# A change to a kernel

A Trainium2 kernel in Tile for eight cores. Each change is traced through the code before it is run; then its result is given, and at the end why.

## The reference

~~~python
import math
import jax, jax.numpy as jnp
from jax import lax
import numpy as np
D_MODEL = 1024
BATCH = 1
SEQ = 1024
DEPTH = 1
CHUNK = 64
D_MIX = D_MODEL
POOL_W = D_MIX // 2
POOL_WINDOWS = (2, 4, 8, 16)
N_POOL = len(POOL_WINDOWS)
POOL_GROUP = POOL_W // N_POOL
ATT_W = D_MIX - POOL_W
N_HEADS = 8
HEAD_DIM = ATT_W // N_HEADS
LEFT_CHUNKS = 8
BAND = (LEFT_CHUNKS + 1) * CHUNK
MAX_REL = 128
N_REL = 2 * MAX_REL + 1
D_FF = 2816
CONV_K = 3
PLE_DIM = 256
IN_COLS = POOL_W + 3 * ATT_W
EPS = 1e-6
kernel_name = "hybrid_pool_chunkattn_convffn_ple"
def rmsnorm(x, g):
    xf = x.astype(jnp.float32)
    y = xf * lax.rsqrt(jnp.mean(xf * xf, axis=-1, keepdims=True) + EPS)
    return (y * g.astype(jnp.float32)).astype(x.dtype)
def pool_mixer(u, w, b, scale):
    B, S, _ = u.shape
    ug = u.reshape(B, S, N_POOL, POOL_GROUP).astype(jnp.float32)
    cs = jnp.cumsum(ug, axis=1)
    cs = jnp.concatenate([jnp.zeros_like(cs[:, :1]), cs], axis=1)
    t = jnp.arange(S)
    pooled = []
    for gi, win in enumerate(POOL_WINDOWS):
        start = jnp.maximum(t + 1 - win, 0)
        cnt = (t + 1 - start).astype(jnp.float32)
        s = cs[:, t + 1, gi] - cs[:, start, gi]
        pooled.append(s / cnt[None, :, None])
    y = (jnp.stack(pooled, axis=2) - ug).astype(u.dtype)
    y = jnp.einsum('bsgc,gcd->bsgd', y, w) + b.reshape(N_POOL, POOL_GROUP)
    return y.reshape(B, S, POOL_W) * scale
def _rel_index():
    i = np.arange(CHUNK)[:, None]
    j = np.arange(BAND)[None, :]
    dist = i + LEFT_CHUNKS * CHUNK - j
    return (np.clip(dist, -MAX_REL, MAX_REL) + MAX_REL).astype(np.int32)
def chunk_attention(q, k, v, rel_bias):
    B, S, H, Dh = q.shape
    nc = S // CHUNK
    pad = LEFT_CHUNKS * CHUNK
    kp = jnp.pad(k, ((0, 0), (pad, 0), (0, 0), (0, 0)))
    vp = jnp.pad(v, ((0, 0), (pad, 0), (0, 0), (0, 0)))
    bias = rel_bias.astype(jnp.float32)[:, _rel_index()]
    qc = q.reshape(B, nc, CHUNK, H, Dh).transpose(1, 0, 2, 3, 4)
    scale = 1.0 / math.sqrt(Dh)
    band_pos = jnp.arange(BAND)
    def one_chunk(args):
        c, qb = args
        kb = lax.dynamic_slice_in_dim(kp, c * CHUNK, BAND, axis=1)
        vb = lax.dynamic_slice_in_dim(vp, c * CHUNK, BAND, axis=1)
        s = jnp.einsum('bqhd,bkhd->bhqk', qb, kb).astype(jnp.float32) * scale + bias
        valid = band_pos + c * CHUNK >= pad
        s = jnp.where(valid[None, None, None, :], s, -jnp.inf)
        pr = jax.nn.softmax(s, axis=-1).astype(vb.dtype)
        return jnp.einsum('bhqk,bkhd->bqhd', pr, vb)
    out = lax.map(one_chunk, (jnp.arange(nc), qc))
    return out.transpose(1, 0, 2, 3, 4).reshape(B, S, H * Dh)
def causal_dwconv(h, w, b):
    S = h.shape[1]
    hp = jnp.pad(h, ((0, 0), (CONV_K - 1, 0), (0, 0)))
    y = hp[:, 0:S] * w[0]
    for kk in range(1, CONV_K):
        y = y + hp[:, kk:kk + S] * w[kk]
    return y + b
def setup_float32(seed: int = 0) -> dict:
    key = jax.random.key(0)
    ks = jax.random.split(key, 20)
    f32 = jnp.float32
    nrm = lambda k, shape, s: (jax.random.normal(k, shape, f32) * s).astype(f32)
    return {
        "x": nrm(ks[0], (BATCH, SEQ, D_MODEL), 1.0),
        "p": nrm(ks[1], (DEPTH, BATCH, SEQ, PLE_DIM), 1.0),
        "norm_mix_g": 1.0 + nrm(ks[2], (DEPTH, D_MODEL), 0.02),
        "w_in": nrm(ks[3], (DEPTH, D_MODEL, IN_COLS), D_MODEL ** -0.5),
        "pool_w": nrm(ks[4], (DEPTH, N_POOL, POOL_GROUP, POOL_GROUP), POOL_GROUP ** -0.5),
        "pool_b": nrm(ks[5], (DEPTH, POOL_W), 0.01),
        "pool_scale": 1.0 + nrm(ks[6], (DEPTH, POOL_W), 0.1),
        "rel_bias": nrm(ks[7], (DEPTH, N_HEADS, N_REL), 0.5),
        "w_out": nrm(ks[8], (DEPTH, D_MIX, D_MODEL), 0.5 * D_MIX ** -0.5),
        "norm_ffn_g": 1.0 + nrm(ks[9], (DEPTH, D_MODEL), 0.02),
        "w_up": nrm(ks[10], (DEPTH, D_MODEL, 2 * D_FF), D_MODEL ** -0.5),
        "conv_w": nrm(ks[11], (DEPTH, CONV_K, D_FF), CONV_K ** -0.5),
        "conv_b": nrm(ks[12], (DEPTH, D_FF), 0.01),
        "w_down": nrm(ks[13], (DEPTH, D_FF, D_MODEL), 0.5 * D_FF ** -0.5),
        "norm_ple_g": 1.0 + nrm(ks[14], (DEPTH, D_MODEL), 0.02),
        "w_ple_gate": nrm(ks[15], (DEPTH, D_MODEL, D_MODEL), D_MODEL ** -0.5),
        "b_ple_gate": nrm(ks[16], (DEPTH, D_MODEL), 0.01),
        "w_ple": nrm(ks[17], (DEPTH, PLE_DIM, D_MODEL), 0.5 * PLE_DIM ** -0.5),
        "final_g": 1.0 + nrm(ks[18], (D_MODEL,), 0.02),
    }
def reference_float32(x, p, norm_mix_g, w_in, pool_w, pool_b, pool_scale, rel_bias, w_out,
              norm_ffn_g, w_up, conv_w, conv_b, w_down, norm_ple_g, w_ple_gate,
              b_ple_gate, w_ple, final_g):
    B, S, _ = x.shape
    h = x
    for i in range(DEPTH):
        hn = rmsnorm(h, norm_mix_g[i])
        z = hn @ w_in[i]
        u = z[..., :POOL_W]
        q, k, v = jnp.split(z[..., POOL_W:], 3, axis=-1)
        q = q.reshape(B, S, N_HEADS, HEAD_DIM)
        k = k.reshape(B, S, N_HEADS, HEAD_DIM)
        v = v.reshape(B, S, N_HEADS, HEAD_DIM)
        a = pool_mixer(u, pool_w[i], pool_b[i], pool_scale[i])
        o = chunk_attention(q, k, v, rel_bias[i])
        h = h + jnp.concatenate([a, o], axis=-1) @ w_out[i]
        hn = rmsnorm(h, norm_ffn_g[i])
        up = hn @ w_up[i]
        gt, val = up[..., :D_FF], up[..., D_FF:]
        gt = causal_dwconv(gt, conv_w[i], conv_b[i])
        h = h + (jax.nn.gelu(gt, approximate=False) * val) @ w_down[i]
        hn = rmsnorm(h, norm_ple_g[i])
        gate = jax.nn.sigmoid(hn @ w_ple_gate[i] + b_ple_gate[i])
        h = h + gate * (p[i] @ w_ple[i])
    return rmsnorm(h, final_g)
_drawn_inputs = setup_float32
def setup_float32(seed=0):
    import zlib
    import numpy as np
    out = dict(_drawn_inputs(seed))
    spreads = {}
    factors = {'norm_mix_g': 8.0,
     'pool_b': 42.288,
     'rel_bias': 3.711,
     'norm_ffn_g': 6.795,
     'conv_b': 39.396,
     'norm_ple_g': 64.0,
     'b_ple_gate': 64.0,
     'final_g': 8.423,
     'p': 2.801,
     'w_ple_gate': 4.211,
     'w_ple': 2.81}
    for name, (base, spread) in spreads.items():
        noise = np.random.default_rng([zlib.crc32(name.encode()), seed]).standard_normal(out[name].shape)
        drawn = base * np.exp(spread * noise) if base else spread * noise
        out[name] = __import__('jax').numpy.asarray(drawn.astype(out[name].dtype))
    for name, factor in factors.items():
        out[name] = (out[name] * factor).astype(out[name].dtype)
    return out
def setup_inputs():
    return {k: jnp.asarray(v).astype(jnp.bfloat16) for k, v in setup_float32(0).items()}
def reference(**inputs):
    out = reference_float32(**{k: v.astype(jnp.float32) for k, v in inputs.items()})
    return jax.tree.map(lambda v: v.astype(jnp.bfloat16), out)
~~~

## The kernel

This version passes the check below.

~~~python
import numpy as np
import ml_dtypes
import concourse.bass as bass
import concourse.tile as tile
from concourse import mybir
BF = mybir.dt.bfloat16
FP = mybir.dt.float16
F32 = mybir.dt.float32
I32 = mybir.dt.int32
ACT = mybir.ActivationFunctionType
ALU = mybir.AluOpType
AX = mybir.AxisListType
EPS = 1e-6
SYNC = mybir.DependencyInfo(mybir.DependencyClass.Sync, mybir.DependencyReason.DATA)
NEG = -1e30
WINDOWS = (2, 4, 8, 16)
def input_shard_spec():
    c8 = ("core_a", "core_b", "hbm")
    return {
        "rel_bias": (None, c8, None),
        "conv_w": (None, None, c8),
        "conv_b": (None, c8),
    }
def _pool_tables():
    tab = np.zeros((8, 128, 3, 128), np.float32)
    tp = np.arange(128)[:, None]
    t = np.arange(128)[None, :]
    for r in range(8):
        win = WINDOWS[r // 2]
        inside = (tp <= t) & (tp > t - win)
        eye = (tp == t).astype(np.float32)
        tab[r, :, 0] = inside / win - eye
        tab[r, :, 1] = ((tp - 128) > t - win) / win
        tab[r, :, 2] = inside / np.minimum(t + 1, win) - eye
    return tab.reshape(8, 128, 384).astype(ml_dtypes.bfloat16)
def _consts():
    c = np.zeros((128, 3, 128), np.float32)
    c[:, 0] = np.eye(128)
    c[:, 1] = np.eye(128)[::-1]
    c[:, 2] = 1.0
    return c.reshape(128, 384).astype(ml_dtypes.bfloat16)
def _aug():
    a = np.zeros((4, 1024), np.float32)
    half = (np.arange(1024) % 128) >= 64
    a[0] = 1.0
    a[1] = np.where(half, -60000.0, 0.0)
    a[2] = 1.0
    a[3] = np.where(half, 0.0, 60000.0)
    return a.astype(np.float16)
def kernel(tc, ins, outs):
    nc = tc.nc
    out = outs[0]
    tab_d = nc.inline_tensor(_pool_tables(), name="pool_tab")
    const_d = nc.inline_tensor(_consts(), name="const_tab")
    aug_d = nc.inline_tensor(_aug(), name="aug_tab")
    ext_d = nc.dram_tensor("ext_bias", [1, 512], BF)
    pid = nc.sync.partition_id()
    me = bass.ds(pid, 1)
    pid2 = nc.scalar.partition_id()
    DMA = nc.sync.dma_start
    DMA2 = nc.scalar.dma_start
    DMA3 = nc.gpsimd.dma_start
    with (
        tc.sbuf_pool(name="sb", bufs=1) as sb,
        tc.sbuf_pool(name="w2", bufs=2) as w2,
        tc.psum_pool(name="pp", bufs=1) as pp,
    ):
        n_ps = [0]
        def ps(shape, dt=F32):
            n_ps[0] += 1
            return pp.tile(shape, dt, name=f"ps{n_ps[0]}", tag="ps", bufs=4)
        def psS(shape, dt=F32):
            n_ps[0] += 1
            return pp.tile(shape, dt, name=f"psS{n_ps[0]}", tag="S", bufs=2)
        big = sb.tile([128, 8192], BF, name="big")
        bigxv = big[:].bitcast(FP).rearrange("p (h k r i) -> p h k r i", h=2, r=8, k=8)
        bigv = big[:].rearrange("p (h k r i) -> p h k r i", h=2, r=8, k=8)
        xnTo = sb.tile([128, 2, 8, 64], FP, name="xnTo")
        msend = [sb.tile([128, 8, 64], BF, name=f"msend{h}") for h in range(2)]
        mrecv = [sb.tile([128, 8, 64], BF, name=f"mrecv{h}") for h in range(2)]
        hn = [sb.tile([128, 8, 64], BF, name=f"hn{h}") for h in range(2)]
        gsend = [[sb.tile([128, 8, 64], BF, name=f"gsend{h}{j}") for j in range(3)] for h in range(2)]
        grecv = [[sb.tile([128, 8, 64], BF, name=f"grecv{h}{j}") for j in range(3)] for h in range(2)]
        otok = sb.tile([128, 1024], BF, name="otok")
        FN = (128, 128, 96)
        shared = [big[:]] + [m[:] for m in mrecv] + [g[:] for hh in grecv for g in hh]
        with (
            tc.collective(replica_groups=[list(range(8))], shared_outs=shared, sems=20) as cc,
            tc.manual_schedule(),
        ):
            sems = list(cc.sems)
            si = 0
            def after(dma, ins):
                tc.add_manual_dep(dma.ins, ins.ins.name, SYNC, reason="load_order")
                return dma
            def send_all(dst, src, pat):
                nonlocal si
                n = cc.remote_dma_broadcast_einops(dst, src, remote_sem=sems[si], repeat=pat)
                cc.wait_inc(sems[si], n, acquire=[dst])
                si += 1
            def a2a(dst, src):
                nonlocal si
                n = cc.remote_dma_broadcast_einops(dst, src, remote_sem=sems[si], rearrange="R p S i -> S p R i")
                cc.wait_inc(sems[si], n, acquire=[dst])
                si += 1
            def rsqrt(dst, src, x, t):
                nc.vector.tensor_scalar(x, src, 1.0 / 1024, EPS, ALU.mult, ALU.add)
                nc.vector.tensor_scalar(dst.bitcast(I32), x.bitcast(I32), -0.5, float(0x5F3759DF), ALU.mult, ALU.add)
                for _ in range(2):
                    nc.vector.scalar_tensor_tensor(t, dst, -0.5, dst, ALU.mult, ALU.mult)
                    nc.vector.tensor_tensor(t, t, x, ALU.mult)
                    nc.vector.scalar_tensor_tensor(dst, t, 1.5, dst, ALU.add, ALU.mult)
            C3 = 0.375**0.5
            def rsqrt3(dst, src, x, t):
                nc.vector.tensor_scalar(x, src, 1.0 / 1024, EPS, ALU.mult, ALU.add)
                nc.vector.tensor_scalar(dst.bitcast(I32), x.bitcast(I32), -0.5, float(0x5F3759DF), ALU.mult, ALU.add)
                nc.vector.scalar_tensor_tensor(t, dst, C3, dst, ALU.mult, ALU.mult)
                nc.vector.tensor_tensor(t, t, x, ALU.mult)
                nc.vector.scalar_tensor_tensor(t, t, -10.0 / 3.0 * C3, t, ALU.add, ALU.mult)
                nc.vector.scalar_tensor_tensor(dst, t, 1.875, dst, ALU.add, ALU.mult)
            def bc(col, n=64):
                return col.unsqueeze(2).to_broadcast([128, col.shape[-1], n])
            warm = sb.tile([128, 2], F32, name="warm")
            nc.vector.memset(warm[:], 0.0)
            wz = w2.tile([128, 640], BF, name="wz", tag="PT")
            nc.vector.memset(wz[:], 0.0)
            nc.scalar.activation(warm[:, 0:1], warm[:, 1:2], ACT.Exp)
            def warm_pe(n):
                z = ps([128, 512])
                for _ in range(n):
                    nc.tensor.matmul(z[:], lhsT=wz[:, 0:128], rhs=wz[:, 0:512], start=True, stop=True)
            cst = sb.tile([128, 384], BF, name="cst")
            DMA2(cst[:], const_d[:])
            ident, anti, ones = cst[:, 0:128], cst[:, 128:256], cst[:, 256:384]
            x_own = sb.tile([128, 1024], BF, name="x_own")
            xv = ins["x"][0].rearrange("(h r t) d -> h r t d", h=2, r=8)
            DMA(x_own[0:64, :], xv[0, me].rearrange("o t d -> (o t) d"))
            DMA2(x_own[64:128, :], xv[1, bass.ds(pid2, 1)].rearrange("o t d -> (o t) d"))
            prm = sb.tile([8, 128], BF, name="prm")
            DMA2(prm[:], ins["norm_mix_g"].rearrange("o (k c) -> (o k) c", c=128))
            prmb = sb.tile([8, 128], BF, name="prmb")
            DMA2(prmb[0:4, :], ins["pool_b"].rearrange("o (k c) -> (o k) c", c=128))
            DMA2(prmb[4:8, :], ins["pool_scale"].rearrange("o (k c) -> (o k) c", c=128))
            DMA2(ext_d[0:1, 0:128], ins["rel_bias"][0, :, 129:257])
            rb = ins["rel_bias"][0, :, 256:257]
            DMA2(ext_d[0:1, 128:256].unsqueeze(2), bass.AP(tensor=rb.tensor, offset=rb.offset, ap=[[1, 1], [0, 128], [1, 1]]))
            prmc = sb.tile([32, 128], BF, name="prmc")
            cvr = sb.tile([4, 352], BF, name="cvr")
            wqk = sb.tile([128, 8, 128], BF, name="wqk")
            wvu = sb.tile([128, 8, 128], BF, name="wvu")
            wi = ins["w_in"][0].rearrange("(k p) c -> p k c", p=128)
            def load_in(dst, base, eng=DMA, p=pid):
                return eng(dst, wi[:, :, bass.ds(p * 64 + base, 64)])
            load_in(wqk[:, :, 0:64], 512)
            pw = sb.tile([128, 4, 128], BF, name="pw")
            DMA(pw[:], ins["pool_w"][0].rearrange("g c d -> c g d"))
            woa = sb.tile([128, 4, 1024], BF, name="woa", tag="w8a")
            wov = ins["w_out"][0, 0:512].rearrange("(g p) d -> p g d", p=128)
            DMA(woa[:, 0:2], wov[:, 0:2])
            DMA(woa[:, 2:4], wov[:, 2:4])
            load_in(wqk[:, :, 64:128], 1024)
            ltab = sb.tile([128, 3, 128], BF, name="ltab")
            H = sb.tile([128, 2, 128], BF, name="H")
            hsrc = ext_d[0:1, 0:256]
            DMA(H[:, 0, :], bass.AP(tensor=hsrc.tensor, offset=0, ap=[[1, 128], [1, 128]]))
            rsrc = ins["rel_bias"][0, :, 1:2]
            DMA(H[:, 1, :], bass.AP(tensor=rsrc.tensor, offset=rsrc.offset, ap=[[1, 128], [1, 128]]))
            QT = sb.tile([128, 1024], FP, name="QT")
            KTn = sb.tile([128, 1024], FP, name="KTn")
            KTf = sb.tile([128, 1024], FP, name="KTf", tag="ktf")
            sc = sb.tile([128, 1], BF, name="sc")
            gts = sb.tile([128, 3, 1032], BF, name="gts")
            nc.gpsimd.memset(sc[:], 1.0)
            nc.gpsimd.memset(QT[64:128, :], 0.0)
            nc.gpsimd.memset(KTf[64:128, :], 0.0)
            DMA3(QT[64:66, :], aug_d[0:2, :])
            DMA3(KTf[64:66, :], aug_d[2:4, :])
            DMA3(sc[64:65, 0:1], ins["rel_bias"][0, :, 256:257])
            nc.gpsimd.memset(KTn[64:128, :], 0.0)
            nc.gpsimd.memset(gts[:, :, 0:8], 0.0)
            warm_pe(12)
            sqx = w2.tile([128, 1024], BF, name="sqx", tag="ct")
            ss = sb.tile([128, 2], F32, name="ss")
            nc.scalar.activation(sqx[:, 0:512], x_own[:, 0:512], ACT.Square, accum_out=ss[:, 0:1])
            nc.vector.scalar_tensor_tensor(sqx[:, 512:1024], x_own[:, 512:1024], 1.0, x_own[:, 512:1024], ALU.mult, ALU.mult, accum_out=ss[:, 1:2])
            rst1 = sb.tile([128, 1], F32, name="rst1")
            rsx1 = sb.tile([128, 1], F32, name="rsx1")
            rstd1 = sb.tile([128, 1], F32, name="rstd1")
            rstt1 = sb.tile([128, 1], F32, name="rstt1")
            nc.vector.tensor_tensor(rst1[:], ss[:, 0:1], ss[:, 1:2], ALU.add)
            identf = sb.tile([128, 128], FP, name="identf")
            nc.vector.tensor_copy(identf[:], ident)
            rsqrt(rstd1[:], rst1[:], rsx1[:], rstt1[:])
            xT = psS([128, 8, 128], BF)
            for k in range(8):
                nc.tensor.transpose(xT[:, k, :], x_own[:, 128 * k : 128 * k + 128], ident)
            prmT = sb.tile([128, 64], F32, name="prmT")
            tpg = ps([128, 64], BF)
            nc.tensor.transpose(tpg[:, 0:8], prm[:], ident[0:8, 0:8])
            nc.scalar.copy(prmT[:, 0:8], tpg[:, 0:8])
            gmix, pb, psc = prmT[:, 0:8], prmT[:, 8:12], prmT[:, 12:16]
            gffn, gple, gfin = prmT[:, 16:24], prmT[:, 24:32], prmT[:, 32:40]
            tpp = ps([128, 4, 128], BF)
            for g in range(4):
                nc.tensor.transpose(tpp[:, g, :], pw[:, g, :], ident)
            warm_pe(2)
            xn = sb.tile([128, 1024], FP, name="xn")
            tx = []
            for q in range(2):
                if q == 0:
                    nc.vector.tensor_scalar(xn[:, 0:512], x_own[:, 0:512], rstd1[:, 0:1], None, ALU.mult)
                else:
                    nc.scalar.activation(xn[:, 512:1024], x_own[:, 512:1024], ACT.Copy, scale=rstd1[:, 0:1])
                tp = ps([128, 4, 128], FP)
                tx.append(tp)
                for k in range(4):
                    nc.tensor.transpose(tp[:, k, :], xn[:, 128 * (4 * q + k) : 128 * (4 * q + k) + 128], identf[:])
            def gather_xn(h):
                ws = []
                for q in range(2):
                    ws += [0]
                    ws[q] = nc.vector.tensor_tensor(xnTo[:, h, 4 * q : 4 * q + 4, :], tx[q][:, :, 64 * h : 64 * h + 64], bc(gmix[:, 4 * q : 4 * q + 4]), ALU.mult)
                send_all(bigxv[:, h], xnTo[:, h], "R p k i -> S p k R i")
                return ws[h]
            tpq = psS([128, 64], BF)
            nc.tensor.transpose(tpq[:, 0:8], prmb[:], ident[0:8, 0:8])
            nc.scalar.copy(prmT[:, 8:16], tpq[:, 0:8])
            w = gather_xn(0)
            after(load_in(wvu[:, :, 0:64], 0), w)
            after(load_in(wvu[:, :, 64:128], 1536, DMA2, pid2), w)
            DMA(ltab[:].rearrange("p a b -> p (a b)"), tab_d[me].rearrange("o p f -> (o p) f"))
            bs = sb.tile([128, 4], BF, name="bs")
            nc.vector.tensor_tensor(bs[:], pb, psc, ALU.mult)
            pwT = sb.tile([128, 4, 128], BF, name="pwT")
            nc.vector.tensor_tensor(pwT[:], tpp[:], bc(psc, 128), ALU.mult)
            w = gather_xn(1)
            wtmp = sb.tile([128, 4, 1024], BF, name="wtmp", tag="w8b")
            Wc = sb.tile([128, 8, 1024], BF, name="Wc")
            after(DMA(Wc[64:128], ins["w_out"][0, 512:1024].rearrange("(r p) d -> p r d", p=64)), w)
            Wcv = Wc[:].rearrange("p (g s) d -> p g s d", s=2)
            for g in range(4):
                for e in range(2):
                    pm = ps([128, 512])
                    nc.tensor.matmul(pm[:], lhsT=pwT[:, g, :], rhs=woa[:, g, 512 * e : 512 * e + 512], start=True, stop=True)
                    if e == 0:
                        nc.scalar.copy(wtmp[:, g, 0:512], pm[:])
                    else:
                        nc.vector.tensor_copy(wtmp[:, g, 512:1024], pm[:])
            pc = ps([128, 8])
            for o in range(8):
                for g in range(4):
                    nc.tensor.matmul(pc[:, o : o + 1], lhsT=woa[:, g, 128 * o : 128 * o + 128], rhs=bs[:, g : g + 1], start=(g == 0), stop=(g == 3))
            cbias = sb.tile([128, 8], F32, name="cbias")
            nc.vector.tensor_copy(cbias[:], pc[:])
            DMA(Wcv[0:64, :, 0, :], wtmp[0:64])
            DMA(Wcv[0:64, :, 1, :], wtmp[64:128])
            nc.gpsimd.memset(H[0:64, 1, 0:64], NEG)
            nc.vector.tensor_scalar(QT[64:66, :], QT[64:66, :], sc[64:66, 0:1], None, ALU.mult)
            xTc = sb.tile([128, 2, 8, 64], F32, name="xTc")
            for h in range(2):
                nc.vector.tensor_tensor(xTc[:, h], xT[:, :, 64 * h : 64 * h + 64], bc(cbias[:]), ALU.add)
            vu = sb.tile([128, 8, 128], BF, name="vu")
            def project_qk(h):
                pq = ps([128, 512])
                for k in range(8):
                    nc.tensor.matmul(pq[:], lhsT=wqk[:, k, :], rhs=bigxv[:, h, k], start=(k == 0), stop=(k == 7))
                cols = slice(512 * h, 512 * h + 512)
                nc.vector.tensor_scalar(QT[0:64, cols], pq[0:64, :], 0.125, None, ALU.mult)
                nc.scalar.copy(KTn[0:64, cols], pq[64:128, :])
                nc.gpsimd.tensor_copy(KTf[0:64, cols], KTn[0:64, cols])
            def project_vu(h):
                pvu = ps([128, 4, 128])
                for t in range(4):
                    for k in range(8):
                        nc.tensor.matmul(pvu[:, t, :], lhsT=bigxv[:, h, k, 2 * t : 2 * t + 2, :].rearrange("p r i -> p (r i)"), rhs=wvu[:, k, :], start=(k == 0), stop=(k == 7))
                nc.vector.tensor_copy(vu[:, 4 * h : 4 * h + 4, :], pvu[:])
            st = [dict() for _ in range(8)]
            def scores(t):
                b0 = max(0, 4 - t)
                q = slice(128 * t, 128 * t + 128)
                S = psS([128, 1024])
                st[t].update(S=S, b0=b0, n=640 - 128 * b0)
                for b in range(b0, 5):
                    kb = t - 4 + b
                    ks = slice(128 * kb, 128 * kb + 128)
                    o = S[:, 128 * b : 128 * b + 128]
                    if b == 0:
                        nc.tensor.matmul(o, lhsT=QT[:, q], rhs=KTf[:, ks], start=True, stop=True)
                    elif b < 3:
                        nc.tensor.matmul(o, lhsT=QT[0:65, q], rhs=KTf[0:65, ks], start=True, stop=True)
                    else:
                        nc.tensor.matmul(o, lhsT=QT[:, q], rhs=KTn[:, ks], start=True, stop=False)
                        nc.tensor.matmul(o, lhsT=H[:, b - 3, :], rhs=anti, start=False, stop=True)
            def soft_exp(t):
                d = st[t]
                Sv = d["S"][:, 128 * d["b0"] : 640]
                nm = w2.tile([128, 1], F32, name="nm", tag="nm", bufs=3)
                nc.vector.tensor_reduce(nm[:], Sv, AX.X, ALU.max, negate=True)
                d["P"] = w2.tile([128, 640], BF, name="P", tag="P", bufs=3)
                d["sm"] = w2.tile([128, 1], F32, name="sm", tag="sm", bufs=3)
                nc.scalar.activation(d["P"][:, : d["n"]], Sv, ACT.Exp, bias=nm[:, 0:1], accum_out=d["sm"][:, 0:1])
            def soft_norm(t):
                d = st[t]
                rs = w2.tile([128, 1], F32, name="rs", tag="rs")
                nc.vector.reciprocal(rs[:], d["sm"][:])
                nc.vector.tensor_scalar(d["P"][:, : d["n"]], d["P"][:, : d["n"]], rs[:, 0:1], None, ALU.mult)
            def flip(t):
                d = st[t]
                n = d["n"]
                pt = ps([128, 640], BF)
                PT = w2.tile([128, 640], BF, name="PT", tag="PT")
                d["PT"] = PT
                for b in range(n // 128):
                    nc.tensor.transpose(pt[:, 128 * b : 128 * b + 128], d["P"][:, 128 * b : 128 * b + 128], ident)
                d["cp"] = (pt, PT, n)
            def flip_copy(t):
                pt, PT, n = st[t]["cp"]
                if t % 2 == 0 or t == 7:
                    nc.scalar.copy(PT[:, :n], pt[:, :n])
                else:
                    nc.vector.tensor_copy(PT[:, :n], pt[:, :n])
            def values(t):
                d = st[t]
                nb = d["n"] // 128
                po = ps([128, 128])
                d["po"] = po
                nc.tensor.matmul(po[0:64, :], lhsT=vu[:, t, 0:64], rhs=ltab[:, 2 if t == 0 else 0, :], start=True, stop=(t == 0))
                if t > 0:
                    nc.tensor.matmul(po[0:64, :], lhsT=vu[:, t - 1, 0:64], rhs=ltab[:, 1, :], start=False, stop=True)
                for b in range(nb):
                    nc.tensor.matmul(po[64:128, :], lhsT=vu[:, t - nb + 1 + b, 64:128], rhs=d["PT"][:, 128 * b : 128 * b + 128], start=(b == 0), stop=(b == nb - 1))
            def values_out(t):
                h, tt = divmod(t, 4)
                return nc.vector.tensor_copy(msend[h][:, 2 * tt : 2 * tt + 2, :].rearrange("p s i -> p (s i)"), st[t]["po"][:])
            mx = [dict(), dict()]
            def mix_mm(h, os):
                if "pm" not in mx[h]:
                    mx[h]["pm"] = ps([128, 8, 64])
                pm = mx[h]["pm"]
                for o in os:
                    for r in range(8):
                        nc.tensor.matmul(pm[:, o, :], lhsT=Wc[:, r, 128 * o : 128 * o + 128], rhs=mrecv[h][:, r, :], start=(r == 0), stop=(r == 7))
            def mix_a(h):
                hr = sb.tile([128, 8, 64], F32, name=f"hr{h}")
                mx[h]["hr"] = hr
                nc.vector.tensor_tensor(hr[:], mx[h]["pm"][:], xTc[:, h], ALU.add)
                sq = w2.tile([128, 8, 64], BF, name="sq", tag="sq")
                mx[h]["sq"] = sq
                nc.scalar.activation(sq[:], hr[:], ACT.Square)
                hg = w2.tile([128, 8, 64], F32, name="hg", tag="th", bufs=1)
                mx[h]["hg"] = hg
                nc.vector.tensor_tensor(hg[:], hr[:], bc(gffn), ALU.mult)
            def mix_b(h):
                pn = ps([128, 64])
                for k in range(8):
                    nc.tensor.matmul(pn[:], lhsT=ones, rhs=mx[h]["sq"][:, k, :], start=(k == 0), stop=(k == 7))
                x = w2.tile([128, 64], F32, name="rsx", tag="rsx")
                t = w2.tile([128, 64], F32, name="rst", tag="rst")
                rstd = w2.tile([128, 64], F32, name="rstd", tag="rstd")
                rsqrt3(rstd[:], pn[:], x[:], t[:])
                nc.vector.tensor_tensor(hn[h][:], mx[h]["hg"][:], rstd[:].unsqueeze(1).to_broadcast([128, 8, 64]), ALU.mult)
                send_all(bigv[:, h], hn[h][:], "R p k i -> S p k R i")
            wple = sb.tile([128, 2, 1024], BF, name="wple")
            p_own = sb.tile([128, 256], BF, name="p_own")
            pT = sb.tile([128, 2, 128], BF, name="pT")
            pl = sb.tile([128, 2, 8, 64], F32, name="pl")
            def ple_t():
                tp = ps([128, 2, 128], BF)
                for k in range(2):
                    nc.tensor.transpose(tp[:, k, :], p_own[:, 128 * k : 128 * k + 128], ident)
                nc.vector.tensor_copy(pT[:], tp[:])
            def ple_mm(h):
                pm = ps([128, 8, 64])
                for o in range(8):
                    for k in range(2):
                        nc.tensor.matmul(pm[:, o, :], lhsT=wple[:, k, 128 * o : 128 * o + 128], rhs=pT[:, k, 64 * h : 64 * h + 64], start=(k == 0), stop=(k == 1))
                nc.scalar.mul(pl[:, h], pm[:], 0.5)
            wg = sb.tile([128, 8, 352], BF, name="wg")
            wv = sb.tile([128, 8, 352], BF, name="wv")
            wu = ins["w_up"][0].rearrange("(k p) f -> p k f", p=128)
            wd = sb.tile([128, 8, 3, 1024], BF, name="wd")
            wds = ins["w_down"][0].rearrange("(r f) d -> f r d", r=8)
            wpg = [None, None]
            pv = ins["p"][0, 0].rearrange("(h r t) d -> h r t d", h=2, r=8)
            def load_up():
                for h in range(2):
                    DMA(p_own[64 * h : 64 * h + 64, :], pv[h, me].rearrange("o t d -> (o t) d"))
                DMA(wple[:], ins["w_ple"][0].rearrange("(k p) d -> p k d", p=128))
                DMA(wg[:], wu[:, :, bass.ds(pid * 352, 352)])
                DMA(wv[:], wu[:, :, bass.ds(pid * 352 + 2816, 352)])
            def load_wd(i, ins_):
                j, rr = divmod(i, 2)
                after(DMA(wd[0 : FN[j], 4 * rr : 4 * rr + 4, j, :], wds[128 * j : 128 * j + FN[j], 4 * rr : 4 * rr + 4, :]), ins_)
            def load_gate(i, ins_):
                wpg[i] = sb.tile([128, 4, 1024], BF, name=f"wpg{i}", tag=("w8a", "w8b")[i])
                after(DMA(wpg[i][:], ins["w_ple_gate"][0, 512 * i : 512 * i + 512].rearrange("(k p) d -> p k d", p=128)), ins_)
            project_qk(0)
            scores(0)
            project_vu(0)
            scores(1)
            soft_exp(0)
            soft_exp(1)
            scores(2)
            soft_norm(0)
            tpr = ps([128, 64], BF)
            cvT = sb.tile([128, 3, 4], F32, name="cvT")
            tpc = ps([128, 3, 4], BF)
            load_up()
            for i, n in enumerate(["norm_ffn_g", "norm_ple_g"]):
                DMA2(prmc[8 * i : 8 * i + 8, :], ins[n].rearrange("o (k c) -> (o k) c", c=128))
            DMA2(prmc[16:24, :], ins["final_g"].rearrange("(k c) -> k c", c=128))
            DMA2(cvr[0:3, :], ins["conv_w"][0])
            DMA2(cvr[3:4, :], ins["conv_b"][:])
            dg = sb.tile([128, 8, 128], BF, name="dg")
            for i in range(8):
                flip(i)
                if i == 0:
                    project_qk(1)
                if i + 2 < 8:
                    soft_exp(i + 2)
                if i + 1 < 8:
                    soft_norm(i + 1)
                if i + 3 < 8:
                    scores(i + 3)
                flip_copy(i)
                if i == 1:
                    project_vu(1)
                if i > 0:
                    values(i - 1)
                    values_out(i - 1)
                    if i == 4:
                        a2a(mrecv[0][:], msend[0][:])
                if i == 3:
                    nc.tensor.transpose(tpr[:, 0:24], prmc[0:24, :], ident[0:24, 0:24])
                    nc.vector.tensor_copy(prmT[:, 16:40], tpr[:, 0:24])
                    for j in range(3):
                        nc.tensor.transpose(tpc[0 : FN[j], j, :], cvr[0:4, 128 * j : 128 * j + FN[j]], ident[0:4, 0:4])
                    nc.vector.tensor_copy(cvT[:, 0:2], tpc[:, 0:2])
                    nc.vector.tensor_copy(cvT[0:96, 2], tpc[0:96, 2])
                if i == 4:
                    ple_t()
                if i == 5:
                    mix_mm(0, range(8))
                if i == 6:
                    mix_a(0)
            values(7)
            values_out(7)
            a2a(mrecv[1][:], msend[1][:])
            mix_b(0)
            nc.scalar.activation(warm[:, 0:1], warm[:, 1:2], ACT.Gelu)
            ple_mm(0)
            ple_mm(1)
            mix_mm(1, range(8))
            mix_a(1)
            mix_b(1)
            nc.gpsimd.tensor_tensor(dg[:], ident.unsqueeze(1).to_broadcast([128, 8, 128]), bc(gfin, 128), ALU.mult)
            def up(h, j):
                f = FN[j]
                pu = psS([128, 2, 512])
                for e, w in enumerate((wg, wv)):
                    for k in range(8):
                        nc.tensor.matmul(pu[0:f, e, :], lhsT=w[:, k, 128 * j : 128 * j + f], rhs=bigv[:, h, k], start=(k == 0), stop=(k == 7))
                o = 8 + 512 * h
                ev = nc.scalar.copy(gts[0:f, j, o : o + 512], pu[0:f, 0, :])
                ct = w2.tile([128, 512], F32, name="ct", tag="ct")
                nc.scalar.activation(ct[0:f], pu[0:f, 0, :], ACT.Identity, bias=cvT[0:f, j, 3:4], scale=cvT[0:f, j, 2:3])
                nc.vector.scalar_tensor_tensor(ct[0:f], gts[0:f, j, o - 1 : o + 511], cvT[0:f, j, 1:2], ct[0:f], ALU.mult, ALU.add)
                nc.vector.scalar_tensor_tensor(ct[0:f], gts[0:f, j, o - 2 : o + 510], cvT[0:f, j, 0:1], ct[0:f], ALU.mult, ALU.add)
                ge = w2.tile([128, 512], F32, name="ge", tag="ge")
                nc.scalar.activation(ge[0:f], ct[0:f], ACT.Gelu)
                nc.vector.tensor_tensor(gsend[h][j][0:f].rearrange("p s i -> p (s i)"), ge[0:f], pu[0:f, 1, :], ALU.mult)
                a2a(grecv[h][j][0:f], gsend[h][j][0:f])
                return ev
            bgz = None
            for h in range(2):
                for j in range(3):
                    ev = up(h, j)
                    i = 3 * h + j
                    if i == 0:
                        load_wd(0, ev)
                        load_wd(1, ev)
                        load_wd(2, ev)
                        bgz = sb.tile([128, 1024], BF, name="bgz", tag="ktf")
                        nc.gpsimd.memset(bgz[:], 0.0)
                    elif i < 4:
                        load_wd(i + 2, ev)
                        if i == 1:
                            DMA(bgz[0:1, :], ins["b_ple_gate"][:])
                    else:
                        load_gate(i - 4, ev)
            dn = [dict(), dict()]
            def down_mm(h, j, os):
                if "pd" not in dn[h]:
                    dn[h]["pd"] = ps([128, 8, 64])
                pd = dn[h]["pd"]
                f = FN[j]
                for o in os:
                    for r in range(8):
                        nc.tensor.matmul(
                            pd[:, o, :],
                            lhsT=wd[0:f, r, j, 128 * o : 128 * o + 128],
                            rhs=grecv[h][j][0:f, r, :],
                            start=(j == 0 and o == 0 and r == 0),
                            stop=(j == 2 and o == 7 and r == 7),
                            skip_group_check=True,
                        )
            HALF = (slice(0, 4), slice(4, 8))
            def down_out(h):
                h2 = sb.tile([128, 8, 64], F32, name=f"h2{h}")
                sq = w2.tile([128, 8, 64], BF, name="sq", tag="sq")
                hp = w2.tile([128, 8, 64], BF, name="hp", tag="hp")
                dn[h].update(h2=h2, sq=sq, hp=hp)
                for c in HALF:
                    nc.vector.tensor_tensor(h2[:, c], dn[h]["pd"][:, c], mx[h]["hr"][:, c], ALU.add)
                    nc.scalar.activation(sq[:, c], h2[:, c], ACT.Square)
                for c in HALF:
                    nc.vector.tensor_tensor(hp[:, c], h2[:, c], bc(gple[:, c]), ALU.mult)
            def down_norm(h):
                pn = ps([128, 64])
                for k in range(8):
                    nc.tensor.matmul(pn[:], lhsT=ones, rhs=dn[h]["sq"][:, k, :], start=(k == 0), stop=(k == 7))
                x = w2.tile([128, 64], F32, name="rsx", tag="rsx")
                t = w2.tile([128, 64], F32, name="rst", tag="rst")
                rstd = w2.tile([128, 64], F32, name="rstd", tag="rstd")
                rsqrt3(rstd[:], pn[:], x[:], t[:])
                sd = w2.tile([128, 64], BF, name="sd", tag="sd")
                nc.vector.tensor_tensor(sd[:], x[:], rstd[:], ALU.mult)
                dn[h].update(rstd=rstd, sd=sd)
            def gate_mm(h, kh, oh):
                if "pg" not in dn[h]:
                    dn[h]["pg"] = [ps([128, 4, 64]) for _ in range(2)]
                pg = dn[h]["pg"][oh]
                for o in range(4):
                    for k in range(4):
                        oc = 128 * (4 * oh + o)
                        nc.tensor.matmul(pg[:, o, :], lhsT=wpg[kh][:, k, oc : oc + 128], rhs=dn[h]["hp"][:, 4 * kh + k, :], start=(kh == 0 and o == 0 and k == 0), stop=False, skip_group_check=True)
            def gate_bias(h, oh):
                for o in range(4):
                    oc = 128 * (4 * oh + o)
                    nc.tensor.matmul(dn[h]["pg"][oh][:, o, :], lhsT=bgz[:, oc : oc + 128], rhs=dn[h]["sd"][:], start=False, stop=(o == 3), skip_group_check=True)
            def gate_elem(h):
                d = dn[h]
                z = w2.tile([128, 8, 64], F32, name="th", tag="th", bufs=1)
                hb = w2.tile([128, 8, 64], BF, name="hb", tag="hb")
                sq = w2.tile([128, 8, 64], BF, name="sq", tag="sq")
                d.update(hb=hb, sqf=sq)
                for oh, c in enumerate(HALF):
                    nc.vector.tensor_tensor(z[:, c], d["pg"][oh][:], d["rstd"][:].unsqueeze(1).to_broadcast([128, 4, 64]), ALU.mult)
                    nc.scalar.activation(z[:, c], z[:, c], ACT.Tanh, scale=0.5)
                for oh, c in enumerate(HALF):
                    nc.vector.scalar_tensor_tensor(z[:, c], z[:, c], 1.0, pl[:, h, c], ALU.add, ALU.mult)
                    nc.vector.tensor_tensor(hb[:, c], d["h2"][:, c], z[:, c], ALU.add)
                    nc.scalar.activation(sq[:, c], hb[:, c], ACT.Square)
            def gate_fin(h, pieces):
                d = dn[h]
                sl = slice(64 * h, 64 * h + 64)
                pn = ps([128, 1])
                po = [ps([128, 512]) for _ in range(2)]
                for k in range(8):
                    nc.tensor.matmul(po[k // 4][sl, 128 * (k % 4) : 128 * (k % 4) + 128], lhsT=d["hb"][:, k, :], rhs=dg[:, k, :], start=True, stop=True)
                for k in range(8):
                    nc.tensor.matmul(pn[sl, :], lhsT=d["sqf"][:, k, :], rhs=ones[:, 0:1], start=(k == 0), stop=(k == 7))
                rf = sb.tile([128, 1], F32, name=f"rf{h}")
                xs = sb.tile([128, 1], F32, name=f"xs{h}")
                ts_ = sb.tile([128, 1], F32, name=f"ts{h}")
                rsqrt3(rf[sl], pn[sl, :], xs[sl], ts_[sl])
                nc.scalar.activation(otok[sl, 0:512], po[0][sl, :], ACT.Copy, scale=rf[sl, 0:1])
                if h == 0:
                    nc.scalar.activation(otok[sl, 512:1024], po[1][sl, :], ACT.Copy, scale=rf[sl, 0:1])
                else:
                    nc.vector.tensor_scalar(otok[sl, 512:1024], po[1][sl, :], rf[sl, 0:1], None, ALU.mult)
                fin = big[:].rearrange("p (r d) -> p r d", r=8)
                ov = out[0].rearrange("(h r t) d -> h t r d", h=2, r=8)
                w = 1024 // pieces
                for c in range(pieces):
                    cs = slice(w * c, w * c + w)
                    send_all(fin[sl, :, cs], otok[sl, cs], "R p d -> S p R d")
                for c in range(pieces):
                    cs = slice(w * c, w * c + w)
                    DMA(ov[h][:, :, cs], fin[sl, :, cs])
            O8 = range(8)
            for j in range(3):
                down_mm(0, j, O8)
            down_out(0)
            down_mm(1, 0, O8)
            down_norm(0)
            for kh in range(2):
                for oh in range(2):
                    gate_mm(0, kh, oh)
            gate_bias(0, 0)
            gate_bias(0, 1)
            gate_elem(0)
            down_mm(1, 1, O8)
            down_mm(1, 2, range(3))
            gate_fin(0, 1)
            down_mm(1, 2, range(3, 8))
            down_out(1)
            gate_mm(1, 0, 0)
            down_norm(1)
            gate_mm(1, 0, 1)
            gate_mm(1, 1, 0)
            gate_bias(1, 0)
            gate_mm(1, 1, 1)
            gate_bias(1, 1)
            gate_elem(1)
            gate_fin(1, 4)
~~~

## The check

Each version is built for the chip and then run in the instruction-level simulator with its race detector on. The run must end, and the outputs must be finite and agree with the reference within bounds. A version can fail by a data race, a semaphore race, a deadlock, NaN or inf, wrong values, a read of memory that it has not written, or a refusal by the build. The simulator fills memory that was never written with NaN and refuses most reads of bytes that still belong to an earlier tile. Tile gives a tile its slot at its first write; tiles of one tag take their slots in the order in which the code first writes them, while other ready work may be reordered; a deadlock over slots is found when the kernel is built. The race detector takes semaphore waits and drains, with what follows from them, as order. Queue order serves between TensorE's matmuls and transposes, except in the row-tile case below; on another engine it does not order a compute instruction's write after an earlier compute instruction's read, whatever the distance. It also counts as data races, when nothing orders them, two engines on one PSUM bank and 32-partition quadrant, reads included; two matmuls from different row tiles of one tiling mode into one bank and quadrant; and two Pool instructions in which different Q7 cores both read or both write the same 16 partitions, the cores being counted from each operand's start partition. A wait on an engine's compute instruction covers its earlier compute instructions. Most reads of SBUF or PSUM bytes last written under another tensor's name are refused, padding included.

## Change 1, to the kernel above

~~~diff
--- before.py
+++ after.py
@@ -139,11 +139,6 @@
             prm = sb.tile([8, 128], BF, name="prm")
             DMA2(prm[:], ins["norm_mix_g"].rearrange("o (k c) -> (o k) c", c=128))
             prmb = sb.tile([8, 128], BF, name="prmb")
-            DMA2(prmb[0:4, :], ins["pool_b"].rearrange("o (k c) -> (o k) c", c=128))
-            DMA2(prmb[4:8, :], ins["pool_scale"].rearrange("o (k c) -> (o k) c", c=128))
-            DMA2(ext_d[0:1, 0:128], ins["rel_bias"][0, :, 129:257])
-            rb = ins["rel_bias"][0, :, 256:257]
-            DMA2(ext_d[0:1, 128:256].unsqueeze(2), bass.AP(tensor=rb.tensor, offset=rb.offset, ap=[[1, 1], [0, 128], [1, 1]]))
             prmc = sb.tile([32, 128], BF, name="prmc")
             cvr = sb.tile([4, 352], BF, name="cvr")
             wqk = sb.tile([128, 8, 128], BF, name="wqk")
@@ -164,7 +159,6 @@
             hsrc = ext_d[0:1, 0:256]
             DMA(H[:, 0, :], bass.AP(tensor=hsrc.tensor, offset=0, ap=[[1, 128], [1, 128]]))
             rsrc = ins["rel_bias"][0, :, 1:2]
-            DMA(H[:, 1, :], bass.AP(tensor=rsrc.tensor, offset=rsrc.offset, ap=[[1, 128], [1, 128]]))
             QT = sb.tile([128, 1024], FP, name="QT")
             KTn = sb.tile([128, 1024], FP, name="KTn")
             KTf = sb.tile([128, 1024], FP, name="KTf", tag="ktf")
@@ -178,11 +172,18 @@
             DMA3(sc[64:65, 0:1], ins["rel_bias"][0, :, 256:257])
             nc.gpsimd.memset(KTn[64:128, :], 0.0)
             nc.gpsimd.memset(gts[:, :, 0:8], 0.0)
+            nc.gpsimd.tensor_scalar(QT[64:66, :], QT[64:66, :], sc[64:66, 0:1], None, ALU.mult)
             warm_pe(12)
             sqx = w2.tile([128, 1024], BF, name="sqx", tag="ct")
             ss = sb.tile([128, 2], F32, name="ss")
             nc.scalar.activation(sqx[:, 0:512], x_own[:, 0:512], ACT.Square, accum_out=ss[:, 0:1])
             nc.vector.scalar_tensor_tensor(sqx[:, 512:1024], x_own[:, 512:1024], 1.0, x_own[:, 512:1024], ALU.mult, ALU.mult, accum_out=ss[:, 1:2])
+            DMA2(ext_d[0:1, 0:128], ins["rel_bias"][0, :, 129:257])
+            rb = ins["rel_bias"][0, :, 256:257]
+            DMA2(ext_d[0:1, 128:256].unsqueeze(2), bass.AP(tensor=rb.tensor, offset=rb.offset, ap=[[1, 1], [0, 128], [1, 1]]))
+            DMA2(prmb[0:4, :], ins["pool_b"].rearrange("o (k c) -> (o k) c", c=128))
+            DMA2(prmb[4:8, :], ins["pool_scale"].rearrange("o (k c) -> (o k) c", c=128))
+            DMA2(H[:, 1, :], bass.AP(tensor=rsrc.tensor, offset=rsrc.offset, ap=[[1, 128], [1, 128]]))
             rst1 = sb.tile([128, 1], F32, name="rst1")
             rsx1 = sb.tile([128, 1], F32, name="rsx1")
             rstd1 = sb.tile([128, 1], F32, name="rstd1")
@@ -191,7 +192,7 @@
             identf = sb.tile([128, 128], FP, name="identf")
             nc.vector.tensor_copy(identf[:], ident)
             rsqrt(rstd1[:], rst1[:], rsx1[:], rstt1[:])
-            xT = psS([128, 8, 128], BF)
+            xT = ps([128, 8, 128], BF)
             for k in range(8):
                 nc.tensor.transpose(xT[:, k, :], x_own[:, 128 * k : 128 * k + 128], ident)
             prmT = sb.tile([128, 64], F32, name="prmT")
@@ -200,7 +201,7 @@
             nc.scalar.copy(prmT[:, 0:8], tpg[:, 0:8])
             gmix, pb, psc = prmT[:, 0:8], prmT[:, 8:12], prmT[:, 12:16]
             gffn, gple, gfin = prmT[:, 16:24], prmT[:, 24:32], prmT[:, 32:40]
-            tpp = ps([128, 4, 128], BF)
+            tpp = psS([128, 4, 128], BF)
             for g in range(4):
                 nc.tensor.transpose(tpp[:, g, :], pw[:, g, :], ident)
             warm_pe(2)
@@ -246,33 +247,37 @@
                         nc.scalar.copy(wtmp[:, g, 0:512], pm[:])
                     else:
                         nc.vector.tensor_copy(wtmp[:, g, 512:1024], pm[:])
-            pc = ps([128, 8])
-            for o in range(8):
-                for g in range(4):
-                    nc.tensor.matmul(pc[:, o : o + 1], lhsT=woa[:, g, 128 * o : 128 * o + 128], rhs=bs[:, g : g + 1], start=(g == 0), stop=(g == 3))
-            cbias = sb.tile([128, 8], F32, name="cbias")
-            nc.vector.tensor_copy(cbias[:], pc[:])
             DMA(Wcv[0:64, :, 0, :], wtmp[0:64])
             DMA(Wcv[0:64, :, 1, :], wtmp[64:128])
             nc.gpsimd.memset(H[0:64, 1, 0:64], NEG)
-            nc.vector.tensor_scalar(QT[64:66, :], QT[64:66, :], sc[64:66, 0:1], None, ALU.mult)
             xTc = sb.tile([128, 2, 8, 64], F32, name="xTc")
-            for h in range(2):
+            cbias = sb.tile([128, 8], F32, name="cbias")
+            def bias_mm():
+                pc = ps([128, 8])
+                for o in range(8):
+                    for g in range(4):
+                        nc.tensor.matmul(pc[:, o : o + 1], lhsT=woa[:, g, 128 * o : 128 * o + 128], rhs=bs[:, g : g + 1], start=(g == 0), stop=(g == 3))
+                nc.vector.tensor_copy(cbias[:], pc[:])
+            def residual(h):
                 nc.vector.tensor_tensor(xTc[:, h], xT[:, :, 64 * h : 64 * h + 64], bc(cbias[:]), ALU.add)
             vu = sb.tile([128, 8, 128], BF, name="vu")
-            def project_qk(h):
+            def qk_mm(h):
                 pq = ps([128, 512])
                 for k in range(8):
                     nc.tensor.matmul(pq[:], lhsT=wqk[:, k, :], rhs=bigxv[:, h, k], start=(k == 0), stop=(k == 7))
+                return pq
+            def qk_out(h, pq):
                 cols = slice(512 * h, 512 * h + 512)
                 nc.vector.tensor_scalar(QT[0:64, cols], pq[0:64, :], 0.125, None, ALU.mult)
                 nc.scalar.copy(KTn[0:64, cols], pq[64:128, :])
                 nc.gpsimd.tensor_copy(KTf[0:64, cols], KTn[0:64, cols])
-            def project_vu(h):
+            def vu_mm(h):
                 pvu = ps([128, 4, 128])
                 for t in range(4):
                     for k in range(8):
                         nc.tensor.matmul(pvu[:, t, :], lhsT=bigxv[:, h, k, 2 * t : 2 * t + 2, :].rearrange("p r i -> p (r i)"), rhs=wvu[:, k, :], start=(k == 0), stop=(k == 7))
+                return pvu
+            def vu_out(h, pvu):
                 nc.vector.tensor_copy(vu[:, 4 * h : 4 * h + 4, :], pvu[:])
             st = [dict() for _ in range(8)]
             def scores(t):
@@ -340,7 +345,7 @@
                 for o in os:
                     for r in range(8):
                         nc.tensor.matmul(pm[:, o, :], lhsT=Wc[:, r, 128 * o : 128 * o + 128], rhs=mrecv[h][:, r, :], start=(r == 0), stop=(r == 7))
-            def mix_a(h):
+            def mix_res(h):
                 hr = sb.tile([128, 8, 64], F32, name=f"hr{h}")
                 mx[h]["hr"] = hr
                 nc.vector.tensor_tensor(hr[:], mx[h]["pm"][:], xTc[:, h], ALU.add)
@@ -349,15 +354,17 @@
                 nc.scalar.activation(sq[:], hr[:], ACT.Square)
                 hg = w2.tile([128, 8, 64], F32, name="hg", tag="th", bufs=1)
                 mx[h]["hg"] = hg
-                nc.vector.tensor_tensor(hg[:], hr[:], bc(gffn), ALU.mult)
-            def mix_b(h):
+                nc.gpsimd.tensor_tensor(hg[:], hr[:], bc(gffn), ALU.mult)
+            def mix_sum(h):
                 pn = ps([128, 64])
+                mx[h]["pn"] = pn
                 for k in range(8):
                     nc.tensor.matmul(pn[:], lhsT=ones, rhs=mx[h]["sq"][:, k, :], start=(k == 0), stop=(k == 7))
+            def mix_norm(h):
                 x = w2.tile([128, 64], F32, name="rsx", tag="rsx")
                 t = w2.tile([128, 64], F32, name="rst", tag="rst")
                 rstd = w2.tile([128, 64], F32, name="rstd", tag="rstd")
-                rsqrt3(rstd[:], pn[:], x[:], t[:])
+                rsqrt3(rstd[:], mx[h]["pn"][:], x[:], t[:])
                 nc.vector.tensor_tensor(hn[h][:], mx[h]["hg"][:], rstd[:].unsqueeze(1).to_broadcast([128, 8, 64]), ALU.mult)
                 send_all(bigv[:, h], hn[h][:], "R p k i -> S p k R i")
             wple = sb.tile([128, 2, 1024], BF, name="wple")
@@ -394,28 +401,47 @@
             def load_gate(i, ins_):
                 wpg[i] = sb.tile([128, 4, 1024], BF, name=f"wpg{i}", tag=("w8a", "w8b")[i])
                 after(DMA(wpg[i][:], ins["w_ple_gate"][0, 512 * i : 512 * i + 512].rearrange("(k p) d -> p k d", p=128)), ins_)
-            project_qk(0)
+            q0 = qk_mm(0)
+            qk_out(0, q0)
+            bias_mm()
             scores(0)
-            project_vu(0)
             scores(1)
             soft_exp(0)
             soft_exp(1)
+            v0 = vu_mm(0)
+            residual(0)
+            soft_norm(0)
+            vu_out(0, v0)
+            soft_norm(1)
             scores(2)
-            soft_norm(0)
-            tpr = ps([128, 64], BF)
-            cvT = sb.tile([128, 3, 4], F32, name="cvT")
-            tpc = ps([128, 3, 4], BF)
+            q1 = qk_mm(1)
+            soft_exp(2)
+            flip(0)
+            qk_out(1, q1)
+            flip_copy(0)
+            scores(3)
+            flip(1)
+            flip_copy(1)
+            soft_exp(3)
+            soft_norm(2)
+            v1 = vu_mm(1)
+            values(0)
+            vu_out(1, v1)
+            values_out(0)
+            residual(1)
+            scores(4)
             load_up()
             for i, n in enumerate(["norm_ffn_g", "norm_ple_g"]):
                 DMA2(prmc[8 * i : 8 * i + 8, :], ins[n].rearrange("o (k c) -> (o k) c", c=128))
             DMA2(prmc[16:24, :], ins["final_g"].rearrange("(k c) -> k c", c=128))
             DMA2(cvr[0:3, :], ins["conv_w"][0])
             DMA2(cvr[3:4, :], ins["conv_b"][:])
+            tpr = ps([128, 64], BF)
+            cvT = sb.tile([128, 3, 4], F32, name="cvT")
+            tpc = ps([128, 3, 4], BF)
             dg = sb.tile([128, 8, 128], BF, name="dg")
-            for i in range(8):
+            for i in range(2, 8):
                 flip(i)
-                if i == 0:
-                    project_qk(1)
                 if i + 2 < 8:
                     soft_exp(i + 2)
                 if i + 1 < 8:
@@ -423,13 +449,15 @@
                 if i + 3 < 8:
                     scores(i + 3)
                 flip_copy(i)
-                if i == 1:
-                    project_vu(1)
-                if i > 0:
-                    values(i - 1)
-                    values_out(i - 1)
-                    if i == 4:
-                        a2a(mrecv[0][:], msend[0][:])
+                values(i - 1)
+                if i == 6:
+                    mix_res(0)
+                if i == 7:
+                    mix_sum(0)
+                values_out(i - 1)
+                if i == 4:
+                    a2a(mrecv[0][:], msend[0][:])
+                    ple_t()
                 if i == 3:
                     nc.tensor.transpose(tpr[:, 0:24], prmc[0:24, :], ident[0:24, 0:24])
                     nc.vector.tensor_copy(prmT[:, 16:40], tpr[:, 0:24])
@@ -437,22 +465,19 @@
                         nc.tensor.transpose(tpc[0 : FN[j], j, :], cvr[0:4, 128 * j : 128 * j + FN[j]], ident[0:4, 0:4])
                     nc.vector.tensor_copy(cvT[:, 0:2], tpc[:, 0:2])
                     nc.vector.tensor_copy(cvT[0:96, 2], tpc[0:96, 2])
-                if i == 4:
-                    ple_t()
                 if i == 5:
                     mix_mm(0, range(8))
-                if i == 6:
-                    mix_a(0)
             values(7)
             values_out(7)
             a2a(mrecv[1][:], msend[1][:])
-            mix_b(0)
+            mix_norm(0)
             nc.scalar.activation(warm[:, 0:1], warm[:, 1:2], ACT.Gelu)
             ple_mm(0)
             ple_mm(1)
             mix_mm(1, range(8))
-            mix_a(1)
-            mix_b(1)
+            mix_res(1)
+            mix_sum(1)
+            mix_norm(1)
             nc.gpsimd.tensor_tensor(dg[:], ident.unsqueeze(1).to_broadcast([128, 8, 128]), bc(gfin, 128), ALU.mult)
             def up(h, j):
                 f = FN[j]
~~~

### Trace

1. The hunks, in order.
   - Hunk 1 removes five DMA2 loads: two into `prmb`, two into DRAM `ext_d`, and the `rb` definition with them.
   - Hunk 2 removes the load of `H[:, 1, :]` and keeps the load of `H[:, 0, :]`.
   - Hunk 3 puts the scaling of `QT[64:66]` on gpsimd. It re-adds the five DMA2 loads and the `H[:, 1, :]` load after the squares of `x_own`.
   - Hunks 4 and 5 move `xT` from tag "S" to tag "ps", and `tpp` from "ps" to "S".
   - Hunk 6 splits the bias, residual, qk and vu work into functions.
   - Hunks 7 and 8 rename the mix parts, put `hg` on gpsimd and keep `pn` in `mx`.
   - Hunks 9 to 11 unroll trips 0 and 1 of the attention loop and reorder the mix calls.

2. Hunks 1 to 3, `ext_d`. Who writes it before its first read?
   - It is `nc.dram_tensor("ext_bias", [1, 512], BF)`, neither an input nor an inline table.
   - Its only writers are `DMA2(ext_d[0:1, 0:128], ...)` and `DMA2(ext_d[0:1, 128:256]...)`.
   - Its only reader is `DMA(H[:, 0, :], bass.AP(tensor=hsrc.tensor, offset=0, ap=[[1, 128], [1, 128]]))`. Row p reads elements p to p+127: row 0 reads 0..127, row 64 reads 64..191, row 127 reads 127..254.
   - Before the change both writers stand above this line. After it, the reader is still in the `wqk` section, while both writers come after `sqx`, below `warm_pe(12)`.

3. Could dependency tracking still put the writes first? Dependencies follow the order of the code. The load of `H[:, 0, :]` now has no earlier writer, so it gets no wait on one. The later writes can only gain a write-after-read wait, which fixes the wrong order. Even with no wait, the sync queue reaches this load without needing `x_own`'s square, and the DMA skill page says nothing orders separate DMAs but a completion semaphore. The load therefore takes bytes of `ext_d` that nothing has written.

4. Does that data matter? `scores(0)` has b0 = 4, so b = 4 uses `H[:, 1, :]`. `scores(1)` has b0 = 3, and b = 3 uses `lhsT=H[:, 0, :]` against `anti`. No later line rewrites `H[:, 0, :]`; the memset covers only `H[0:64, 1, 0:64]`. The unwritten fill is NaN, so it would spread into `S` and every probability of tile 1. The fault is met earlier, at the DMA that reads `ext_d`.

5. The other moved loads. `prmb` is first read by the transpose into `tpq`, which is still below its loads. `H[:, 1, :]` is loaded before the memset of its corner, and `rsrc` is defined above the load. These are sound.

6. `QT[64:66]` on Pool.
   - The writers are the memset of `QT[64:128]`, then the DMA of `aug_d`. The scalar column comes from the memset of `sc` and the DMA into `sc[64:65]`.
   - Core 4 wrote `sc[65]` in the memset, while an operand starting at 64 is read by core 0. The GPSIMD skill page warns that Pool program order does not order that.
   - The DMA into `sc` overlaps the memset and waits for it, and the scaling reads that DMA's result, so the chain closes the question.
   - The operands are SBUF only. Whether Pool takes the bf16 pointer scalar, the Trainium skill does not say.

7. PSUM slots: can `xT` hold a "ps" slot until `residual(1)`?
   - `xT` is 8·128·2 = 2048 bytes, one bank. `tpp` fits a slot of tag "S".
   - Is a slot reused in strict rotation? In the passing code `dn[1]["pd"]` is held across `pn`, two `pg`, and the `po` and `pn` of `gate_fin(0)`, then written again. Rotation would deadlock there, so free slots are taken.
   - Three slots then circulate. `tx[0]` and `tx[1]` are live with `xT`: three. Next come the eight `pm`, each copied out.
   - `q1` and the `pt` of `flip(0)` with `xT` make three. `v1` and `po` of `values(0)` with `xT` make three, and `vu_out(1)`, `values_out(0)` and `residual(1)` release them. Four is never exceeded.

8. Tag "S": `tpp`, `tpq`, then S0 and S1 take the slots freed by the copy of `tpq` and by `pwT`. S2 needs `soft_exp(0)`, S3 needs `soft_exp(1)`, S4 needs `soft_exp(2)`; each is issued earlier. In the loop, trip 2 writes S5 after `soft_exp(3)`, and trip 4 writes S7 after `soft_exp(5)` of trip 3.

9. Tags "P" and "PT". P3 needs `flip(0)`, which precedes `soft_exp(3)`. P4 in trip 2 needs `flip(1)`. PT2 needs `values(0)`, and PT7 needs `values(5)`, in trip 6. `scores(4)` reads columns 512 and up, after `qk_out(1)`. All are issued in time.

10. Mix.
   - `hg` reads `hr` and `gffn`, both SBUF; `gffn` is written in trip 3 and `mix_res(0)` runs in trip 6.
   - Tag "th" has one slot: `mix_norm(0)` reads `hg` before `mix_res(1)` writes.
   - `pn` of `mix_sum(0)` is held from trip 7 to `mix_norm(0)`, beside `po` of tile 7: two slots.
   - `mix_mm(0)` waits for a send of trip 4. No cycle appears.

11. Weighing. The slot changes and the Pool moves hold on the printed lines, with the bf16 scalar on Pool a small open point. The read of `ext_d` ahead of both its writers is certain on every schedule that respects the code's dependencies, and it happens early. The forecast is a read of never-written DRAM by the load of `H[:, 0, :]`; if the read itself were let through, NaN in the scores of tile 1 would follow.

Verdict before the run: it reads memory that it has not written, or goes out of bounds (chance of passing: 4 in 100).

### Result

The version produced NaN or inf.

~~~text
concourse.bass_interp.WorkerFailure: Worker process crashed during simulation: 1 (exit code 1), 2 (exit code 1), 3 (exit code 1), 4 (exit code 1), 5 (exit code 1), 6 (exit code 1), 7 (exit code 1), 8 (exit code 1)
Worker 1 raised bass_rust.NonfiniteError: ext_bias has 16384 nan elements, 100%
(The other workers' errors are in this exception's `raised`, and on stderr.)
~~~

## Trying a fix

Step 2 found it: the load of `H[:, 0, :]` precedes both writers of `ext_d`. The message's `ext_bias` is that tensor, and its 16384 NaN elements are the 128 by 128 elements of this one load. The load must follow both writes.

~~~diff
--- before.py
+++ after.py
@@ -158,5 +158,4 @@
             H = sb.tile([128, 2, 128], BF, name="H")
             hsrc = ext_d[0:1, 0:256]
-            DMA(H[:, 0, :], bass.AP(tensor=hsrc.tensor, offset=0, ap=[[1, 128], [1, 128]]))
             rsrc = ins["rel_bias"][0, :, 1:2]
             QT = sb.tile([128, 1024], FP, name="QT")
@@ -182,4 +181,5 @@
             rb = ins["rel_bias"][0, :, 256:257]
             DMA2(ext_d[0:1, 128:256].unsqueeze(2), bass.AP(tensor=rb.tensor, offset=rb.offset, ap=[[1, 1], [0, 128], [1, 1]]))
+            DMA(H[:, 0, :], bass.AP(tensor=hsrc.tensor, offset=0, ap=[[1, 128], [1, 128]]))
             DMA2(prmb[0:4, :], ins["pool_b"].rearrange("o (k c) -> (o k) c", c=128))
             DMA2(prmb[4:8, :], ins["pool_scale"].rearrange("o (k c) -> (o k) c", c=128))
~~~

With both writers earlier in the code, the load gains waits on them, and elements 0 to 254 are all written. It stays ahead of `scores(1)`, and the writers on the scalar queue need nothing from the sync queue's later work, so no cycle arises. No tile or slot is added. The remaining risk is a fault that the early stop hid, such as one in the Pool scaling with its bf16 scalar. Chance of passing: 85 in 100.

The patched version passed the check.

The run confirms that the read of `ext_d` was the only fault the check found; the patched version was not run on a chip. The patch cures the fault: both writes now come before the load in the code. No other load on the sync queue stands between the old place and the new one, so the load of `H[:, 0, :]` keeps its place in that queue and only gains the waits on the two writes. The patch gives up no part of the change. No other printed line reads `ext_d`, so no other place needs mending.

## Why change 1 failed

The rule that decides the case is that Tile tracks each access against the accesses before it in the code, so a reader placed above its writers gets no wait on them. Before the change, both writers stood above the load, and the recorded dependency protected it.

On a chip the DMA would copy whatever DRAM holds instead of the bias, and `scores(1)` would use it at b = 3. What DRAM would hold there is not run.

The trace in hindsight. The forecast named the right read, though the result is filed under NaN or inf and not under a read of unwritten memory. Steps 2 and 3 decided it and hold. The first run stopped at that read, so the NaN scores of step 4 were not seen. Step 1 is false in "removes five DMA2 loads" and "re-adds the five DMA2 loads": there are four, two into `prmb` and two into `ext_d`; the remaining removed line defines `rb`. The patched version keeps the Pool scaling of `QT[64:66]` with its bf16 scalar and the moves of `xT` and `tpp` between tags, so the open point of step 6 is settled for the check, though not for a chip, and the build found no deadlock over the slots of steps 7 to 9.

To carry over. When a change moves the writes that fill a buffer, a DRAM scratch tensor included, find every reader that needs what they write and check that it still stands below them, because Tile orders accesses by their order in the code.
